# A change to a kernel

A Trainium2 kernel in Tile. Each change is traced through the code before it is run; then its result is given, and at the end why.

## The inputs

From the reference program:

~~~python
D_MODEL = 2048
BATCH = 1
SEQ = 256
DEPTH = 1
RET_HEADS = 8
RET_QK_DIM = 128
RET_V_DIM = 256
RET_CHUNK = 128
RET_ROPE_BASE = 10000.0
SWA_Q_HEADS = 32
SWA_KV_HEADS = 8
SWA_HEAD_DIM = 64
SWA_WINDOW = 128
SWA_BLOCK = 128
D_FF = 5632
NORM_EPS = 1e-6
NEG_INF = -1e30
RET_QK_W = RET_HEADS * RET_QK_DIM
RET_V_W = RET_HEADS * RET_V_DIM
SWA_Q_W = SWA_Q_HEADS * SWA_HEAD_DIM
SWA_KV_W = SWA_KV_HEADS * SWA_HEAD_DIM
IN_SIZES = [RET_QK_W, RET_QK_W, RET_V_W, RET_V_W, SWA_Q_W, SWA_KV_W, SWA_KV_W, D_MODEL, D_MODEL]
IN_WIDTH = sum(IN_SIZES)
IN_SPLITS = [int(v) for v in np.cumsum(IN_SIZES)[:-1]]
N_MOD = 9
kernel_name = 'hybrid_retention_swa_macaron_adaln'
_drawn_inputs = setup_inputs
def setup_inputs(seed: int = 0) -> dict:
    key = jax.random.key(seed)
    ks = jax.random.split(key, 18)
    f32 = jnp.float32
    D = D_MODEL
    def nrm(k, shape, scale):
        return jax.random.normal(k, shape, f32) * scale
    return {
        'x': nrm(ks[0], (BATCH, SEQ, D), 1.0),
        'c': nrm(ks[1], (BATCH, D), 1.0),
        'w_ada': nrm(ks[2], (DEPTH, D, N_MOD * D), 0.5 * D ** -0.5),
        'b_ada': nrm(ks[3], (DEPTH, N_MOD * D), 0.01),
        'norm_ffn1': 1.0 + nrm(ks[4], (DEPTH, D), 0.02),
        'w_ffn1_gu': nrm(ks[5], (DEPTH, D, 2 * D_FF), D ** -0.5),
        'w_ffn1_down': nrm(ks[6], (DEPTH, D_FF, D), D_FF ** -0.5),
        'norm_mix': 1.0 + nrm(ks[7], (DEPTH, D), 0.02),
        'w_in': nrm(ks[8], (DEPTH, D, IN_WIDTH), D ** -0.5),
        'w_ret_branch': nrm(ks[9], (DEPTH, RET_V_W, D), RET_V_W ** -0.5),
        'w_swa_branch': nrm(ks[10], (DEPTH, SWA_Q_W, D), SWA_Q_W ** -0.5),
        'w_out': nrm(ks[11], (DEPTH, D, D), D ** -0.5),
        'sinks': nrm(ks[12], (DEPTH, SWA_Q_HEADS), 1.0),
        'norm_ffn2': 1.0 + nrm(ks[13], (DEPTH, D), 0.02),
        'w_ffn2_gu': nrm(ks[14], (DEPTH, D, 2 * D_FF), D ** -0.5),
        'w_ffn2_down': nrm(ks[15], (DEPTH, D_FF, D), D_FF ** -0.5),
        'norm_final': 1.0 + nrm(ks[16], (D,), 0.02),
    }
def setup_inputs(seed=0):
    import zlib
    import numpy as np
    out = dict(_drawn_inputs(seed))
    spreads = {}
    factors = {'b_ada': 6.85,
     'norm_ffn1': 8.0,
     'norm_mix': 8.0,
     'sinks': 64.0,
     'norm_ffn2': 21.86,
     'norm_final': 8.57}
    for name, (base, spread) in spreads.items():
        noise = np.random.default_rng([zlib.crc32(name.encode()), seed]).standard_normal(out[name].shape)
        drawn = base * np.exp(spread * noise) if base else spread * noise
        out[name] = __import__('jax').numpy.asarray(drawn.astype(out[name].dtype))
    for name, factor in factors.items():
        out[name] = (out[name] * factor).astype(out[name].dtype)
    return out
~~~

## The kernel

This version passes the check below. Parts that the changes do not touch are left out, as marked.

~~~python
from contextlib import ExitStack
import numpy as np
import concourse.bass as bass
import concourse.tile as tile
from concourse import mybir
from concourse._compat import with_exitstack
F32 = mybir.dt.float32
F32R = mybir.dt.float32r
U16 = mybir.dt.uint16
AF = mybir.ActivationFunctionType
ALU = mybir.AluOpType
AX = mybir.AxisListType
PSUM = bass.MemoryType.PSUM
P = 128
S = 256
D = 2048
DFF = 5632
NT = S // P
KD = D // P
KF = DFF // P
CH = 512
KB = 4
EPS = 1e-6
RAWS = 4
EARLY = 8
RH, RDK, RDV = 8, 128, 256
QH, KVH, HD = 32, 8, 64
O_RQ, O_RK, O_RV, O_RG = 0, 1024, 2048, 4096
O_SQ, O_SK, O_SV, O_GR, O_GS = 6144, 8192, 8704, 9216, 11264
C_ID = 0
C_COS = C_ID + P
C_SIN = C_COS + NT * 64
C_MASK = C_SIN + NT * 64
C_DEC = C_MASK + 3 * P
C_END = C_DEC + RH * 2 * P
# ... lines 36 to 44 left out
    before = np.where(i[None, :] > i[:, None], 0.0, -1e30).astype(f)
    lg = np.log(1.0 - 2.0 ** (-5.0 - np.arange(RH, dtype=np.float64)))
    dq = i[None, :] - i[:, None]
    dec = np.zeros((P, RH, 2, P))
# ... lines 49 to 89 left out
):
# ... lines 91 to 93 left out
    one = ctx.enter_context(tc.tile_pool(name="one", bufs=1))
    raws = ctx.enter_context(tc.tile_pool(name="raws", bufs=RAWS))
    wsp = ctx.enter_context(tc.tile_pool(name="wsp", bufs=3))
    asp = ctx.enter_context(tc.tile_pool(name="asp", bufs=2))
    slots = ctx.enter_context(tc.tile_pool(name="slots", bufs=4))
    tmp = ctx.enter_context(tc.tile_pool(name="tmp", bufs=5))
    flat = ctx.enter_context(tc.tile_pool(name="flat", bufs=3))
    back = ctx.enter_context(tc.tile_pool(name="back", bufs=4))
    two = ctx.enter_context(tc.tile_pool(name="two", bufs=2))
    psa = ctx.enter_context(tc.tile_pool(name="psa", bufs=4, space=PSUM))
    psm = ctx.enter_context(tc.tile_pool(name="psm", bufs=2, space=PSUM))
    psd = ctx.enter_context(tc.tile_pool(name="psd", bufs=2, space=PSUM))
    uid = [0]
    def nm(s):
        uid[0] += 1
        return f"{s}_{uid[0]}"
    def acc_bank():
        return psa.tile([P, CH], F32, tag="acc", name=nm("pa"))
    def bank():
        return psm.tile([P, CH], F32, tag="ps", name=nm("ps"))
    def side_bank():
        return psd.tile([P, CH], F32, tag="pd", name=nm("pd"))
    def t512():
        return tmp.tile([P, CH], F32, tag="t512", name=nm("t"))
    def a512():
        return t512()
    def slot():
        return slots.tile([P, KD * S], F32, tag="slot", name=nm("slot"))
    def small(n, tag):
        return two.tile([P, n], F32, tag=tag, name=nm(tag))
    small_c = one.tile([P, C_DEC], F32, tag="small_c", name="small_c")
    ident = small_c[:, C_ID : C_ID + P]
    c_row = one.tile([P, D], F32, tag="row", name="c_row")[0:1, :]
# ... lines 127 to 129 left out
    def small_loads():
        nc.sync.dma_start(ident, consts[:, C_ID : C_ID + P])
        for i, src in enumerate((norm_ffn1, norm_mix, norm_ffn2)):
            nc.sync.dma_start(
                rows[i * KD : (i + 1) * KD, :P], src[0].rearrange("(k p) -> k p", p=P)
            )
        nc.sync.dma_start(rows[:, P : 2 * P], b_rows[:P])
        nc.sync.dma_start(rows[: 9 * KD - P, 2 * P : 3 * P], b_rows[P:])
    x_sb = one.tile([P, NT, D], F32, tag="x", name="x_sb")
    eps = one.tile([P, 1], F32, tag="eps", name="eps")
# ... lines 140 to 142 left out
    sink_b = one.tile([P, QH], F32, tag="sink", name="sink_b")
    cact = one.tile([P, D], F32, tag="cact", name="cact")
# ... lines 145 to 148 left out
    gains = one.tile([P, 3, KD], F32, tag="gains", name="gains")
    bcols = one.tile([P, 9, KD], F32, tag="bcols", name="bcols")
# ... lines 151 to 163 left out
    modc = one.tile([P, 9, KD], F32, tag="modc", name="modc")
    AQ = 4
    def ada_load(m, k, w, loads=1):
        src = w_ada[(m * KD + k) * P : (m * KD + k + 1) * P, :]
        for i in range(loads):
            at = slice(i * D // loads, (i + 1) * D // loads)
            nc.sync.dma_start(w[:, at], src[:, at])
    def ada_pass(k, w, sums, q, passes=AQ):
        at = slice(q * D // passes, (q + 1) * D // passes)
        nc.vector.tensor_tensor_reduce(
            out=w[:, at],
            in0=w[:, at],
            in1=cact[:, at],
            scale=1.0,
            scalar=0.0,
            op0=ALU.mult,
            op1=ALU.add,
            accum_out=sums[:, k, q : q + 1],
        )
    def ada_sums():
        return two.tile([P, KD, AQ], F32, tag="sums", name=nm("sums"))
    def ada_end(m, ks, sums, i=None, passes=AQ):
        dest = modc[:, m, ks]
        nc.vector.tensor_reduce(out=dest, in_=sums[:, ks, :passes], axis=AX.X, op=ALU.add)
        nc.vector.tensor_add(dest, dest, bcols[:, m, ks])
        if i is not None:
            nc.vector.tensor_mul(dest, dest, gains[:, i, ks])
    def raw_row():
        raw = raws.tile([P, KB, CH], F32, tag="raw", name=nm("raw"))
        return raw.rearrange("p k n -> p (k n)")
    def two_rows():
        both = slot()
        turn = [both[:, :D], both[:, D:]]
        def place():
            turn.append(turn.pop(0))
            return turn[-1]
        return place
    def conditioning(outputs, place, behind):
        tiles = [(m, k) for m, _, _ in outputs for k in range(KD)]
        held = {}
        step = 0
        for m, gain, row in outputs:
            sums = ada_sums()
            for k in range(KD):
                for q in range(AQ):
# ... lines 209 to 222 left out
                    yield
    def gate_out(m, row):
        ps = bank()
        nc.tensor.transpose(ps[:KD, :P], modc[:, m, :], ident)
        flat = t512()[:KD, :P]
        nc.scalar.mul(flat, ps[:KD, :P], row)
        nc.gpsimd.dma_start(gate_d[m // 3].rearrange("(k p) -> k p", p=P), flat)
    def gate_row():
        return one.tile([P, D], F32, tag="row", name=nm("row"))
    gate_d = [tc.dram_tile([D], F32, name=f"gate_d{i}") for i in range(3)]
    def gate_load(row, m):
        return nc.gpsimd.dma_start(row, gate_d[m // 3][None, :].broadcast_to([P, D]))
    pace = {"steps": iter(()), "rate": 0.0, "due": 0.0, "behind": None}
    def set_pace(outputs, halves, place, ahead):
        assert next(pace["steps"], None) is None
        pace["steps"] = conditioning(outputs, place, pace["behind"])
        pace["rate"] = len(outputs) * KD * AQ / halves
        pace["due"] = 0.0
        pace["ahead"] = ahead
    def tick():
        pace["due"] += pace["rate"]
        while pace["due"] >= 1.0:
            pace["due"] -= 1.0
            next(pace["steps"], None)
    turns = []
    def turn_step():
        for one_turn in list(turns):
            if next(one_turn, turns) is turns:
                turns.remove(one_turn)
    def soon(one_turn):
        next(one_turn)
        turns.append(one_turn)
    side = []
    def step():
        while side:
            try:
                next(side[0])
                break
            except StopIteration:
                side.pop(0)
    def load(w, kb, c0):
        raw = raws.tile([P, KB, CH], F32, tag="raw", name=nm("raw"))
        nc.sync.dma_start(
            raw,
            w[kb * KB * P : (kb + 1) * KB * P, c0 : c0 + CH].rearrange(
                "(k p) n -> p k n", p=P
            ),
        )
        return raw
    def products(banks, ah, al, wh, wl, starts, ends, halves=range(NT)):
        n = ah.shape[1]
        for j in range(n):
            first, last = starts and j == 0, ends and j == n - 1
            for t in halves:
                ts = slice(t * P, (t + 1) * P)
                ps = banks[t]
                nc.tensor.matmul(ps, ah[:, j, ts], wh[:, j, :], start=first, stop=False)
                nc.tensor.matmul(ps, al[:, j, ts], wh[:, j, :], start=False, stop=False)
                nc.tensor.matmul(ps, ah[:, j, ts], wl[:, j, :], start=False, stop=last)
    def split(pool, tag, src, n, hi_engine="act"):
        k = src.shape[1]
        hi = pool.tile([P, 2, n], F32R, tag=tag + "h", name=nm(tag + "h"))[:, :k, :]
        lo = pool.tile([P, 2, n], F32R, tag=tag + "l", name=nm(tag + "l"))[:, :k, :]
        cast.append(nc.scalar.copy(hi, src).ins)
        del cast[:-1]
        nc.vector.tensor_sub(lo, src, hi.bitcast(F32))
        return hi, lo
    cast = []
    def pair_tile():
        return asp.tile([P, 2, CH], F32, tag="a", name=nm("a"))
    class Held:
        def __init__(self):
            self.hi = one.tile([P, KD, S], F32R, tag="hh", name=nm("hh"))
            self.lo = one.tile([P, KD, S], F32R, tag="hl", name=nm("hl"))
        def pair(self, k2):
            return self.hi[:, 2 * k2 : 2 * k2 + 2, :], self.lo[:, 2 * k2 : 2 * k2 + 2, :]
    class Whole:
        def __init__(self, tiles):
            self.tiles = tiles
        def pair(self, k2, home=None):
            t = self.tiles[k2 * 2 // KD]
            j = (2 * k2) % KD
            v = t.rearrange("p (k s) -> p k s", s=S)[:, j : j + 2, :]
            if home is None:
                both = pair_tile()
                home = [both[:, i].bitcast(F32R) for i in range(2)]
            hi, lo = (one_half.rearrange("p (k s) -> p k s", k=2) for one_half in home)
            nc.scalar.copy(hi, v)
            nc.vector.tensor_sub(lo, v, hi.bitcast(F32))
            return hi, lo
    def gemm_part(act, w, col0s, banks, kb, KT, ahead=None):
        pairs = [act.pair(kb * 2 + h) for h in range(2)]
# ... lines 315 to 327 left out
    def gemm(act, w, col0s, KT=KD, ahead=None):
        banks = [[acc_bank() for _ in range(NT)] for _ in col0s]
        for kb in range(KT // KB):
            gemm_part(act, w, col0s, banks, kb, KT, None if kb else ahead)
            step()
        return banks
    def home_tile():
        return slots.tile([P, 2, KD * P], F32R, tag="slot", name=nm("home"))
    def views_of(home):
        return [home[:, i].rearrange("p (k n) -> p k n", n=CH) for i in range(2)]
    def home_views():
        return views_of(home_tile())
    def at_first_use(make):
        made = []
        def get():
            if not made:
                made.append(make())
            return made[0]
        return get
    def weight(w, kb, c0, home=None):
        raw = load(w, kb, c0)
        def part(h):
            src = raw[:, 2 * h : 2 * h + 2, :]
            if home is None:
                return split(wsp, "w", src, CH)
            hi, lo = (home[i][:, 2 * h : 2 * h + 2, :] for i in range(2))
            nc.scalar.copy(hi, src)
            nc.vector.tensor_sub(lo, src, hi.bitcast(F32))
            return hi, lo
        return part
    def weight_by_parts(w, kb, c0, home=None):
        raw = load(w, kb, c0)
        made = {}
        def high(h):
            if home is None:
                made[h] = [
                    wsp.tile([P, 2, CH], F32R, tag=tag, name=nm(tag)) for tag in ("wh", "wl")
                ]
            else:
                views = home()
                made[h] = [view[:, 2 * h : 2 * h + 2, :] for view in views]
            nc.scalar.copy(made[h][0], raw[:, 2 * h : 2 * h + 2, :])
        def low(h):
            hi, lo = made[h]
            pace["behind"] = nc.vector.tensor_sub(
                lo, raw[:, 2 * h : 2 * h + 2, :], hi.bitcast(F32)
            )
        return high, low, made
    def transpose_to(dest, src_of, n, ps=None):
        ps = ps or bank()
        for j in range(n):
            nc.tensor.transpose(ps[:, j * P : (j + 1) * P], src_of(j), ident)
        nc.any.tensor_copy(dest, ps[:, : n * P])
    def words(t):
        return t.bitcast(U16).rearrange("p (n i) -> p n i", i=2)
    def turn_by_dma(dest, src, pool=flat, tag="flat"):
        held = {}
        def apart():
            planes = pool.tile([P, CH], F32, tag=tag, name=nm("flat"))
            planes = planes.bitcast(U16).rearrange("p (i n) -> p i n", i=2)
            with tc.issue_after(cast[-1]):
                for i in range(2):
                    nc.scalar.copy(planes[:, i, :], words(src)[:, :, i])
            held["planes"] = planes
        def turn():
            turned = back.tile([P, 2, KB, P], U16, tag="back", name=nm("back"))
            nc.sync.dma_start_transpose(
                turned.rearrange("p i k n -> p (i k) n"),
                held["planes"].rearrange("p i n -> p (i n)"),
            )
            held["turned"] = turned
        into = dest.bitcast(U16).rearrange("p k (s i) -> p k s i", i=2)
        def together():
            with tc.issue_after(cast[-1]):
                for i in range(2):
                    nc.scalar.copy(into[:, :, :, i], held["turned"][:, i])
        return apart, turn, together
    def rsqrt(v, n):
        r = small(n, f"rs{n}")
        q = small(n, f"rq{n}")
        nc.scalar.activation(r, v, AF.Sqrt)
        nc.vector.reciprocal(r, r)
        nc.vector.tensor_mul(q, r, r)
        nc.vector.tensor_mul(q, q, v)
        nc.vector.tensor_scalar(
            out=q, in0=q, scalar1=-0.5, scalar2=1.5, op0=ALU.mult, op1=ALU.add
        )
        nc.vector.tensor_mul(r, r, q)
        return r
    def flat_tile():
        return flat.tile([P, CH], F32, tag="flat", name=nm("flat"))
    def square_sum(dest, src, unread=side_bank):
        nc.scalar.activation(unread(), src, AF.Square, accum_out=dest)
    def root_table():
        nc.scalar.activation(small(1, "root"), eps, AF.Abs_reciprocal_sqrt)
    def mean_of_three(ssq, t):
        b = small(1, "base")
        nc.vector.tensor_reduce(
            out=b, in_=ssq[:, t * 4 : t * 4 + 3], axis=AX.X, op=ALU.add
        )
        nc.vector.tensor_scalar(
            out=b, in0=b, scalar1=1.0 / D, scalar2=EPS, op0=ALU.mult, op1=ALU.add
        )
        return b
    HALF = -0.5
    class Root:
        def __init__(self, ssq, t):
            self.base = mean_of_three(ssq, t)
            self.last = ssq[:, t * 4 + 3 : t * 4 + 4]
            self.r, self.v, self.q = (small(1, tag) for tag in ("rs1", "var", "rq1"))
        def root(self):
            nc.scalar.activation(
                self.r, self.last, AF.Abs_reciprocal_sqrt, bias=self.base, scale=1.0 / D
            )
        def mean(self):
            nc.vector.tensor_scalar(
                out=self.v, in0=self.last, scalar1=1.0 / D, scalar2=self.base,
                op0=ALU.mult, op1=ALU.add,
            )
        def near(self):
            nc.vector.scalar_tensor_tensor(
                out=self.q, in0=self.v, scalar=self.r, in1=self.r, op0=ALU.mult, op1=ALU.mult
            )
        def nearer(self):
            nc.vector.scalar_tensor_tensor(
                out=self.r, in0=self.q, scalar=-3.0, in1=self.r, op0=ALU.add, op1=ALU.mult
            )
        def all(self):
            for piece in (self.root, self.mean, self.near, self.nearer):
                piece()
            return self.r
    def modulated(held, k, src, m_shift, act=False):
        h = t512()[:, :S]
        scale = modc[:, m_shift + 1, k : k + 1]
        shift = modc[:, m_shift, k : k + 1]
        if act:
            nc.scalar.activation(h, src, AF.Identity, bias=shift, scale=scale)
        else:
            nc.vector.tensor_scalar(
                out=h, in0=src, scalar1=scale, scalar2=shift, op0=ALU.mult, op1=ALU.add
            )
        nc.scalar.copy(held.hi[:, k, :], h)
        nc.vector.tensor_sub(held.lo[:, k, :], h, held.hi[:, k, :].bitcast(F32))
    def add_gated(bank, t, c0, gate, ssq):
        y = t512()
        xs = x_sb[:, t, c0 : c0 + CH]
        nc.vector.tensor_mul(y, bank, gate[:, c0 : c0 + CH])
        nc.vector.tensor_add(xs, xs, y)
        ci = c0 // CH
        square_sum(ssq[:, t * 4 + ci : t * 4 + ci + 1], xs)
    def later(work, then=None, quick=False):
        (a0, t0, m0), (a1, t1, m1) = work
        order = [a0, a1, None, None, None, t0, t1, None, m0]
        for f in order[:7] + order[7 + quick :]:
            yield
            if f is not None:
                f()
        m1()
        if then is not None:
            then()
    def later_by_pairs(work):
        for apart, _, _ in work:
            apart()
        for _ in range(5):
            yield
        for a in range(0, len(work), 2):
            for which in (1, 2):
                yield
                for parts in work[a : a + 2]:
                    parts[which]()
    def later_by_three(work):
        (a0, t0, m0), (a1, t1, m1), (a2, t2, m2), (a3, t3, m3) = work
        yield
        for fs in (
            (a0,), (a1,), (a2,), (), (t0, t1), (t2,), (a3,), (m0,), (m1,), (m2,), (), (t3,),
            (), (m3,),
        ):
            for f in fs:
                f()
            yield
    def later_at_once(work):
        for which, steps in enumerate((4, 1, 0)):
            for parts in work:
                parts[which]()
            for _ in range(steps):
                yield
    def swiglu_up(banks_g, banks_u, tiles, ci, parts=None, by_dma=False):
        k0 = ci * KB
        dest = tiles[k0 // KD].rearrange("p (k s) -> p k s", s=S)
        kk = k0 % KD
        work = []
# ... lines 519 to 535 left out
        if work:
            turns.append(later(work))
    def ffn_up(held, w, tiles, first, bg=None, turned=(), ahead=None):
        for ci in range(first, DFF // CH):
            bg = bg or gemm(held, w, [ci * CH])[0]
            bu = gemm(held, w, [DFF + ci * CH], ahead=ahead)[0]
            swiglu_up(bg, bu, tiles, ci, by_dma=ci in turned)
            bg = ahead = None
    ORDERED = {mybir.EngineType.PE, mybir.EngineType.DVE, mybir.EngineType.Activation}
    def spare_of(held):
        return [
            t[:, KD // 2 :, :].rearrange("p (k a) s -> p k (a s)", a=2)
            for t in (held.hi, held.lo)
        ]
    def down_product(act, w, gate, KT, spare, before, after):
# ... lines 551 to 560 left out
        with tc.manual_schedule(engines=ORDERED):
# ... lines 562 to 564 left out
            def place(kb, h):
                if kb >= a:
                    halves = home[:, (kb - a) * 2 + h].rearrange("p (i n) -> p i n", i=2)
                    return [halves[:, i] for i in range(2)]
                if kb == a - 1:
                    return None
                return [back.tile([P, CH], F32R, tag="back", name=nm("back")) for _ in range(2)]
# ... lines 572 to 585 left out
            def last(t, which):
                for kb, h, (wh, wl) in which:
                    products(
                        banks[1], *pairs[kb][h], wh, wl, kb + h == 0, kb == b and h == 1, [t]
                    )
# ... lines 591 to 596 left out
            def gated(t):
                y[t] = t512()
                nc.vector.tensor_mul(y[t], banks[1][t], gate[:, c0 : c0 + CH])
            def added(t):
                xs = x_sb[:, t, c0 : c0 + CH]
                nc.vector.tensor_add(xs, xs, y[t])
            def squared(t):
                square_sum(
                    ssq[:, t * 4 + 3 : t * 4 + 4], x_sb[:, t, c0 : c0 + CH], flat_tile
                )
# ... lines 607 to 611 left out
    ORDER = """
# ... lines 613 to 620 left out
    ON_ACT = (2, 3, 3, 3, 2, 3, 3, 3)
    def into_norm(m_shift, w, c0, c1):
# ... lines 623 to 625 left out
        parts = {}
        def before():
            wt = weight(w, 0, c0, home_views())
            for h in range(2):
                parts[0, h] = wt(h)
        def after(roots, adding, tail):
# ... lines 632 to 637 left out
            def norm(t, kb):
                xn[t, kb] = flat_tile()
                xs = x_sb[:, t, kb * CH : (kb + 1) * CH]
                nc.vector.tensor_scalar(
                    out=xn[t, kb], in0=xs, scalar1=roots[t].r, scalar2=HALF,
                    op0=ALU.mult, op1=ALU.mult,
                )
            def turn(t, kb):
                ps[t, kb] = bank(), side_bank()
                for j in range(KB):
                    js = slice(j * P, (j + 1) * P)
                    to = ps[t, kb][j >= ON_ACT[t * 4 + kb]]
                    nc.tensor.transpose(to[:, js], xn[t, kb][:, js], ident)
# ... lines 651 to 670 left out
            def of_held(t, kb):
                ks, ts = slice(kb * KB, (kb + 1) * KB), slice(t * P, (t + 1) * P)
                h4 = hs[t, kb].rearrange("p (k s) -> p k s", s=P)
                return h4, held.hi[:, ks, ts], held.lo[:, ks, ts]
            def high(t, kb):
                h4, hi, _ = of_held(t, kb)
                nc.scalar.copy(hi, h4)
            def low(t, kb):
                h4, hi, lo = of_held(t, kb)
                nc.vector.tensor_sub(lo, h4, hi.bitcast(F32))
            def head(t, kb, h):
                if not banks:
                    banks.extend(acc_bank() for _ in range(NT))
                k2 = kb * 2 + h
                products(
                    banks, *held.pair(k2), *parts[kb, h], k2 == 0, 2 * k2 + 2 == KD, [t]
                )
# ... lines 688 to 708 left out
    part = [slot() for _ in range(3)]
    tiles = [slot(), part[0]]
    ring = [tiles[0][:, :D], tiles[0][:, D:]]
    beside = [pair_tile() for _ in range(2)]
    behind = [[back.tile([P, CH], F32, tag="back", name=nm("back")) for _ in range(NT)] for _ in range(2)]
    def part_of(n):
        if n < 2:
            return behind[n]
        if n >= 14:
            return [beside[n - 14][:, t, :] for t in range(NT)]
        at = ((n - 2) % 4) * NT * CH
        return [part[(n - 2) // 4][:, at + t * CH : at + (t + 1) * CH] for t in range(NT)]
# ... lines 721 to 723 left out
    def place(m, k):
        if k < 1:
            rows_of[m, k] = raw_row()
        else:
            ring.append(ring.pop(0))
            rows_of[m, k] = ring[-1]
        ada_load(m, k, rows_of[m, k], 2 if k < 2 else 1)
# ... lines 731 to 760 left out
        for ci in range(4):
# ... lines 762 to 771 left out
    def load_blocks(n, ks):
        raw = raws.tile([P, KB, CH], F32, tag="raw", name=nm("raw"))
        c0 = (n % 2) * DFF + (n // 2) * CH
        nc.sync.dma_start(
            raw[:, : len(ks), :],
            gu[ks[0] * P : (ks[-1] + 1) * P, c0 : c0 + CH].rearrange("(k p) n -> p k n", p=P),
        )
        return raw
# ... lines 780 to 789 left out
        for raw, part in pieces:
# ... lines 791 to 804 left out
    def to_parts(n):
        for p, b in zip(part_of(n), banks.pop(n)):
            if n in moved:
                nc.vector.tensor_add(p, p, b)
            else:
                nc.scalar.copy(p, b)
        moved.add(n)
    ROWS_FFN1 = [(2, None, 0.5), (4, 1, None), (3, None, None)]
    row_ring = []
    def place_row():
        return row_ring[0]() if row_ring else raw_row()
    for _ in group(groups[0]):
        pass
    for g, ks in enumerate(groups):
# ... lines 819 to 825 left out
        for i, n in enumerate(order):
# ... lines 827 to 836 left out
            elif n % 2:
                swiglu_up(
                    banks.pop(n - 1),
                    banks.pop(n),
                    tiles,
                    n // 2,
# ... lines 843 to 845 left out
    gate = gate_row()
    tiles.append(slot())
    row_ring.append(two_rows())
    pace["rate"] = (192 - 32) / 117
    pace["ahead"] = AQ
    ffn_up(held, gu, tiles, EARLY, turned=range(EARLY, DFF // CH - 1))
    gate_in = gate_load(gate, 2)
    wi = w_in[0]
    held, head, ahead, *calls = into_norm(3, wi, O_SK, O_SV)
    down_product(Whole(tiles), dn, gate, KF, spare_of(held), *calls)
    dec = one.tile([P, D], F32, tag="row", name="dec")
    nc.gpsimd.dma_start(dec, consts[:, C_DEC:])
    set_pace([(7, 2, None), (6, None, None), (5, None, 1.0)], 262, raw_row, 2)
    def in_chunk(c0):
        return gemm(held, wi, [c0])[0]
    with tc.issue_after(gate_in.ins):
        nc.gpsimd.dma_start(small_c[:, C_COS:], consts[:, C_COS:C_DEC])
        nc.gpsimd.dma_start(sink_b, sinks.broadcast_to([P, QH]))
    kvs = slot()
    skt = kvs[:, : KVH * S].rearrange("p (h s) -> p h s", h=KVH)
    sv = kvs[:, KVH * S : KVH * S + NT * CH].rearrange("p (t n) -> p t n", t=NT)
    b = head
    work = []
    for t in range(NT):
        for g in range(2):
            kd = t512()
            nc.vector.tensor_copy(
                kd.rearrange("p (h a d) -> p h a d", h=4, a=2),
                b[t][:, g * 256 : (g + 1) * 256]
                .rearrange("p (h d) -> p h d", h=4)[:, :, None, :]
                .broadcast_to([P, 4, 2, HD]),
            )
            work.append(
                turn_by_dma(skt[:, g * 4 : g * 4 + 4, t * P : (t + 1) * P], kd)
            )
    turns.append(later_by_three(work))
    b = gemm(held, wi, [O_SV], ahead=ahead)[0]
    for t in range(NT):
        nc.any.tensor_copy(sv[:, t, :], b[t])
    qo = slot().rearrange("p (k s) -> p k s", s=S)
    mask = small_c[:, C_MASK : C_MASK + 3 * P]
    def window_weights(pair):
        kv = pair // 2
        lg = pair_tile()[:, :, : 3 * P]
        both = [side_bank() for _ in range(2)]
        halves = [slice(i * HD, (i + 1) * HD) for i in range(2)]
        with tc.high_priority(offset=300):
            for ps, hs in zip(both, halves):
                nc.tensor.matmul(
                    ps[:, :P], qo[hs, pair, :P], skt[hs, kv, :P], start=True, stop=True
                )
            for ps, hs in zip(both, halves):
                nc.tensor.matmul(
                    ps[:, P : 3 * P], qo[hs, pair, P:], skt[hs, kv, :], start=True, stop=True
                )
        for i, ps in enumerate(both):
            nc.vector.scalar_tensor_tensor(
                out=lg[:, i, :],
                in0=ps[:, : 3 * P],
                scalar=HD**-0.5,
                in1=mask,
                op0=ALU.mult,
                op1=ALU.add,
            )
        mx = small(4, "mx")
        m2 = mx.rearrange("p (t i) -> p t i", t=2)
        nc.vector.tensor_reduce(out=m2[:, 0, :], in_=lg[:, :, :P], axis=AX.X, op=ALU.max)
        nc.vector.tensor_reduce(out=m2[:, 1, :], in_=lg[:, :, P:], axis=AX.X, op=ALU.max)
        sb = sink_b[:, 2 * pair : 2 * pair + 2]
        nc.vector.tensor_tensor(
            out=m2, in0=m2, in1=sb[:, None, :].broadcast_to([P, 2, 2]), op=ALU.max
        )
        ng = small(4, "ng")
        nc.vector.tensor_scalar(out=ng, in0=mx, scalar1=-1.0, scalar2=None, op0=ALU.mult)
        se = small(4, "se")
        nc.vector.tensor_tensor(
            out=se.rearrange("p (t i) -> p t i", t=2),
            in0=ng.rearrange("p (t i) -> p t i", t=2),
            in1=sb[:, None, :].broadcast_to([P, 2, 2]),
            op=ALU.add,
        )
        nc.scalar.activation(se, se, AF.Exp)
        sm = small(4, "sm")
        for t in range(2):
            for i in range(2):
                seg = lg[:, i, :P] if t == 0 else lg[:, i, P:]
                z = 2 * t + i
                nc.scalar.activation(
                    seg, seg, AF.Exp, bias=ng[:, z : z + 1], accum_out=sm[:, z : z + 1]
                )
        nc.vector.tensor_add(sm, sm, se)
        nc.vector.reciprocal(sm, sm)
        for t in range(2):
            for i in range(2):
                seg = lg[:, i, :P] if t == 0 else lg[:, i, P:]
                z = 2 * t + i
                nc.vector.tensor_scalar(
                    out=seg, in0=seg, scalar1=sm[:, z : z + 1], scalar2=None, op0=ALU.mult
                )
        return lg
    def window_values(pair, lg):
        kv = pair // 2
        prs = []
        for i in range(2):
            pr = a512()
            transpose_to(
                pr[:, : 3 * P], lambda j: lg[:, i, j * P : (j + 1) * P], 3, bank()
            )
            prs.append(pr)
        po = bank()
        vs = slice(kv * HD, (kv + 1) * HD)
        halves = [slice(i * HD, (i + 1) * HD) for i in range(2)]
        with tc.high_priority(offset=300):
            for hs, pr in list(zip(halves, prs))[::-1]:
                nc.tensor.matmul(
                    po[hs, :P], sv[:, 0, vs], pr[:, :P], start=True, stop=True
                )
            for t in range(2):
                for hs, pr in list(zip(halves, prs))[::-1]:
                    nc.tensor.matmul(
                        po[hs, P:S],
                        sv[:, t, vs],
                        pr[:, (t + 1) * P : (t + 2) * P],
                        start=t == 0,
                        stop=t == 1,
                    )
        nc.any.tensor_copy(qo[:, pair, :], po[:, :S])
    before = []
    def window(pair):
        lg = window_weights(pair)
        yield
        if before:
            window_values(*before.pop())
        before.append((pair, lg))
        if pair == QH // 2 - 1:
            yield
            window_values(*before.pop())
        yield
    for ci in range(4):
        b = in_chunk(O_SQ + ci * CH)
        work = []
        for t in range(NT):
            u = t512()
            nc.any.tensor_copy(u, b[t])
            work.append(turn_by_dma(qo[:, ci * 4 : ci * 4 + 4, t * P : (t + 1) * P], u))
        pairs = range(ci * 4, ci * 4 + 4)
        soon(later(work, lambda pairs=pairs: side.extend(window(pair) for pair in pairs)))
    qk = slot().rearrange("p (a h s) -> p a h s", a=2, h=RH)
    kept = set()
    for a, off in ((0, O_RQ), (1, O_RK)):
        for ci in range(2):
            b = in_chunk(off + ci * CH)
            work = []
            for t in range(NT):
                u = t512()
                v = t512()
                p4 = b[t].rearrange("p (h a d) -> p h a d", h=4, a=2)
                u4 = u.rearrange("p (h a d) -> p h a d", h=4, a=2)
                v4 = v.rearrange("p (h a d) -> p h a d", h=4, a=2)
                cos = small_c[:, C_COS + t * 64 : C_COS + (t + 1) * 64]
                sin = small_c[:, C_SIN + t * 64 : C_SIN + (t + 1) * 64]
                nc.vector.tensor_mul(
                    u.rearrange("p (g d) -> p g d", d=64),
                    b[t].rearrange("p (g d) -> p g d", d=64),
                    cos[:, None, :].broadcast_to([P, 8, 64]),
                )
                for i in range(2):
                    nc.vector.tensor_mul(
                        v4[:, :, i, :],
                        p4[:, :, 1 - i, :],
                        sin[:, None, :].broadcast_to([P, 4, 64]),
                    )
                nc.vector.tensor_sub(u4[:, :, 0, :], u4[:, :, 0, :], v4[:, :, 0, :])
                nc.vector.tensor_add(u4[:, :, 1, :], u4[:, :, 1, :], v4[:, :, 1, :])
                work.append(
                    turn_by_dma(qk[:, a, ci * 4 : ci * 4 + 4, t * P : (t + 1) * P], u)
                )
            soon(later(work, lambda heads=(a, ci): kept.add(heads)))
    vo = slot().rearrange("p (t n) -> p t n", t=NT)
    def retention(h):
        assert {(0, h // 4), (1, h // 4)} <= kept
        ps = side_bank()
        nc.tensor.matmul(
            ps[:, :S], qk[:, 1, h, :P], qk[:, 0, h, :], start=True, stop=True
        )
        nc.tensor.matmul(
            ps[:, S : S + P], qk[:, 1, h, P:], qk[:, 0, h, P:], start=True, stop=True
        )
        sc = a512()
        dh = dec[:, h * S : (h + 1) * S]
        nc.vector.tensor_mul(sc[:, :S], ps[:, :S], dh)
        nc.vector.tensor_mul(sc[:, S : S + P], ps[:, S : S + P], dh[:, :P])
        yield
        hv = slice(h * RDV, (h + 1) * RDV)
        po = side_bank()
        nc.tensor.matmul(po[:, :RDV], sc[:, :P], vo[:, 0, hv], start=True, stop=True)
        nc.tensor.matmul(po[:, RDV:], sc[:, P:S], vo[:, 0, hv], start=True, stop=False)
        nc.tensor.matmul(
            po[:, RDV:], sc[:, S : S + P], vo[:, 1, hv], start=False, stop=True
        )
        v = small(NT, "rvar")
        junk = a512()
        for t in range(NT):
            nc.scalar.activation(
                junk[:, t * RDV : (t + 1) * RDV],
                po[:, t * RDV : (t + 1) * RDV],
                AF.Square,
                accum_out=v[:, t : t + 1],
            )
        nc.vector.tensor_scalar(
# ... lines 1056 to 1067 left out
    for ci in range(4):
# ... lines 1069 to 1072 left out
    def gates(p):
        sg = slot().rearrange("p (g i t n) -> p g i t n", g=2, i=2, t=NT)
        for g, off in ((0, O_GR), (1, O_GS)):
            for i in range(2):
                b = in_chunk(off + (2 * p + i) * CH)
                for t in range(NT):
                    nc.scalar.activation(sg[:, g, i, t, :], b[t], AF.Sigmoid)
        return sg
# ... lines 1081 to 1084 left out
    for ci in range(4):
        b = in_chunk(O_RG + ci * CH)
        work = []
# ... lines 1088 to 1092 left out
        soon(later(work, quick=ci == 3))
# ... lines 1094 to 1097 left out
    for p in range(2):
        sg = first if p == 0 else gates(p)
        c0s = [(2 * p + i) * CH for i in range(2)]
        for g, a, w in ((1, a_swa, w_swa_branch), (0, a_ret, w_ret_branch)):
            assert g == 1 or not turns
            banks = gemm(a, w[0], c0s)
            for i in range(2):
                for t in range(NT):
                    nc.vector.tensor_mul(sg[:, g, i, t, :], sg[:, g, i, t, :], banks[i][t])
        work = []
        for i in range(2):
            for t in range(NT):
                m = sg[:, 0, i, t, :]
                nc.vector.tensor_add(m, m, sg[:, 1, i, t, :])
                k0 = (2 * p + i) * KB
                dest = mt[:, k0 : k0 + KB, t * P : (t + 1) * P]
                if p == 0 or i == 1:
                    work.append(turn_by_dma(dest, m, tmp, "t512"))
                    continue
                transpose_to(dest, lambda j: m[:, j * P : (j + 1) * P], KB)
        soon(later_by_pairs(work) if p == 0 else later_at_once(work))
    gate_load(gate, 5)
    a_m = Whole([mt.rearrange("p k s -> p (k s)")])
    held, head, ahead, *calls = into_norm(6, w_ffn2_gu[0], 0, DFF)
    down_product(a_m, w_out[0], gate, KD, spare_of(held), *calls)
    gate = gate_row()
    tiles = [slot() for _ in range(3)]
    set_pace([(8, None, 0.5)], 160, raw_row, 2)
    ffn_up(held, w_ffn2_gu[0], tiles, 0, head, range(DFF // CH - 1), ahead)
    gf = one.tile([P, KD * S], F32, tag="hh", name="gf")[:, :D]
    spare = one.tile([P, 2, KD * P], F32R, tag="hl", name="spare")
    nc.gpsimd.dma_start(gf, norm_final[None, :].broadcast_to([P, D]))
    gate_load(gate, 8)
    def final(roots, adding, tail):
        for t in range(NT):
            o = [t512() for _ in range(4)]
            def scaled(ci):
                cs = slice(ci * CH, (ci + 1) * CH)
                if ci != 1:
                    nc.vector.tensor_mul(o[ci], x_sb[:, t, cs], gf[:, cs])
                else:
                    nc.vector.scalar_tensor_tensor(
                        out=o[ci], in0=x_sb[:, t, cs], scalar=HALF, in1=gf[:, cs],
                        op0=ALU.mult, op1=ALU.mult,
                    )
# ... lines 1143 to 1164 left out
_INS = [
# ... lines 1166 to 1183 left out
_OUTS = [((1, S, D), "float32")]
def kernel(**inputs):
# ... lines 1186 to 1195 left out
    for name, v in given.items():
        a = _np.ascontiguousarray(v)
        arrays[f"in_{name}_dram"] = a
        args.append(
            nc.dram_tensor(
# ... lines 1201 to 1203 left out
    for i, (shape, dtype) in enumerate(_OUTS):
        dt = _mybir.dt.from_np(_np.dtype(dtype))
        args.append(nc.dram_tensor(f"out_{i}_dram", shape, dt, kind="ExternalOutput").ap())
# ... lines 1207 to 1212 left out
~~~

## The check

Each version is built for the chip and then run in the instruction-level simulator with its race detector on. The run must end, and the outputs must be finite and agree with the reference within bounds. A version can fail by a data race, a semaphore race, a deadlock, NaN or inf, wrong values, a read of memory that it has not written, or a refusal by the build. The simulator fills memory that was never written with NaN and refuses most reads of bytes that still belong to an earlier tile. Tile gives a tile its slot at its first write; tiles of one tag take their slots in the order in which the code first writes them, while other ready work may be reordered; a deadlock over slots is found when the kernel is built.

## Change 1, to the kernel above

~~~diff
--- before.py
+++ after.py
@@ -285,9 +285,10 @@
         lo = pool.tile([P, 2, n], F32R, tag=tag + "l", name=nm(tag + "l"))[:, :k, :]
         cast.append(nc.scalar.copy(hi, src).ins)
         del cast[:-1]
-        nc.vector.tensor_sub(lo, src, hi.bitcast(F32))
+        low.append(nc.vector.tensor_sub(lo, src, hi.bitcast(F32)).ins)
+        del low[:-1]
         return hi, lo
-    cast = []
+    cast, low = [], []
     def pair_tile():
         return asp.tile([P, 2, CH], F32, tag="a", name=nm("a"))
     class Held:
@@ -853,9 +854,13 @@
     wi = w_in[0]
     held, head, ahead, *calls = into_norm(3, wi, O_SK, O_SV)
     down_product(Whole(tiles), dn, gate, KF, spare_of(held), *calls)
-    dec = one.tile([P, D], F32, tag="row", name="dec")
-    nc.gpsimd.dma_start(dec, consts[:, C_DEC:])
-    set_pace([(7, 2, None), (6, None, None), (5, None, 1.0)], 262, raw_row, 2)
+    x_d = tc.dram_tile([NT, P, D], F32, name="x_d")
+    for t in range(NT):
+        nc.gpsimd.dma_start(x_d[t], x_sb[:, t, :])
+    soft = one.tile([P, NT * D], F32, tag="x", name="soft")
+    planes_of = one.tile([P, D], F32, tag="row", name="planes_of")
+    RATE_SOFT, RATE_AFTER = 0.15, 0.98
+    set_pace([(7, 2, None), (6, None, None), (5, None, 1.0)], 192 / 0.98, raw_row, 2)
     def in_chunk(c0):
         return gemm(held, wi, [c0])[0]
     with tc.issue_after(gate_in.ins):
@@ -884,103 +889,126 @@
         nc.any.tensor_copy(sv[:, t, :], b[t])
     qo = slot().rearrange("p (k s) -> p k s", s=S)
     mask = small_c[:, C_MASK : C_MASK + 3 * P]
-    def window_weights(pair):
-        kv = pair // 2
-        lg = pair_tile()[:, :, : 3 * P]
-        both = [side_bank() for _ in range(2)]
-        halves = [slice(i * HD, (i + 1) * HD) for i in range(2)]
+    QUADS, HQ = QH // 4, 4
+    W3 = 3 * P
+    logits = soft[:, : HQ * W3].rearrange("p (h n) -> p h n", h=HQ)
+    turned_p = soft[:, HQ * W3 : 2 * HQ * W3].rearrange("p (h b q) -> p h b q", h=HQ, b=3)
+    planes = planes_of.bitcast(U16)[:, : 4 * HQ // 2 * W3].rearrange(
+        "p (a i n) -> p a i n", a=2, i=2
+    )
+    halves = [slice(i * HD, (i + 1) * HD) for i in range(2)]
+    asked, dec = set(), []
+    def quad_weights(g):
+        assert g // 2 in asked
+        late = [side_bank() for _ in range(2)]
+        early_q = [bank() for _ in range(2)]
         with tc.high_priority(offset=300):
-            for ps, hs in zip(both, halves):
-                nc.tensor.matmul(
-                    ps[:, :P], qo[hs, pair, :P], skt[hs, kv, :P], start=True, stop=True
+            for ps, qs, n in ((late, slice(P, S), S), (early_q, slice(0, P), P)):
+                for a in range(2):
+                    for i, hs in enumerate(halves):
+                        nc.tensor.matmul(
+                            ps[i][:, a * n : (a + 1) * n],
+                            qo[hs, 2 * g + a, qs], skt[hs, g, :n], start=True, stop=True,
+                        )
+        by_half = logits.rearrange("p (a i) n -> p a i n", a=2)
+        for ps, ns in ((late, slice(P, W3)), (early_q, slice(0, P))):
+            n = ns.stop - ns.start
+            for i in range(2):
+                nc.vector.scalar_tensor_tensor(
+                    out=by_half[:, :, i, ns],
+                    in0=ps[i][:, : 2 * n].rearrange("p (a n) -> p a n", a=2),
+                    scalar=HD**-0.5,
+                    in1=mask[:, None, ns].broadcast_to([P, 2, n]),
+                    op0=ALU.mult,
+                    op1=ALU.add,
                 )
-            for ps, hs in zip(both, halves):
-                nc.tensor.matmul(
-                    ps[:, P : 3 * P], qo[hs, pair, P:], skt[hs, kv, :], start=True, stop=True
-                )
-        for i, ps in enumerate(both):
-            nc.vector.scalar_tensor_tensor(
-                out=lg[:, i, :],
-                in0=ps[:, : 3 * P],
-                scalar=HD**-0.5,
-                in1=mask,
-                op0=ALU.mult,
-                op1=ALU.add,
-            )
-        mx = small(4, "mx")
-        m2 = mx.rearrange("p (t i) -> p t i", t=2)
-        nc.vector.tensor_reduce(out=m2[:, 0, :], in_=lg[:, :, :P], axis=AX.X, op=ALU.max)
-        nc.vector.tensor_reduce(out=m2[:, 1, :], in_=lg[:, :, P:], axis=AX.X, op=ALU.max)
-        sb = sink_b[:, 2 * pair : 2 * pair + 2]
-        nc.vector.tensor_tensor(
-            out=m2, in0=m2, in1=sb[:, None, :].broadcast_to([P, 2, 2]), op=ALU.max
-        )
-        ng = small(4, "ng")
+        mx, ng, se, sm = (small(2 * HQ, tag) for tag in ("mx", "ng", "se", "sm"))
+        m2, n2, s2 = (v.rearrange("p (t i) -> p t i", t=2) for v in (mx, ng, se))
+        parts_of = (logits[:, :, :P], logits[:, :, P:])
+        for t, of_t in enumerate(parts_of):
+            nc.vector.tensor_reduce(out=m2[:, t, :], in_=of_t, axis=AX.X, op=ALU.max)
+        sb = sink_b[:, HQ * g : HQ * (g + 1)][:, None, :].broadcast_to([P, 2, HQ])
+        nc.vector.tensor_tensor(out=m2, in0=m2, in1=sb, op=ALU.max)
         nc.vector.tensor_scalar(out=ng, in0=mx, scalar1=-1.0, scalar2=None, op0=ALU.mult)
-        se = small(4, "se")
-        nc.vector.tensor_tensor(
-            out=se.rearrange("p (t i) -> p t i", t=2),
-            in0=ng.rearrange("p (t i) -> p t i", t=2),
-            in1=sb[:, None, :].broadcast_to([P, 2, 2]),
-            op=ALU.add,
-        )
+        nc.vector.tensor_tensor(out=s2, in0=n2, in1=sb, op=ALU.add)
         nc.scalar.activation(se, se, AF.Exp)
-        sm = small(4, "sm")
-        for t in range(2):
-            for i in range(2):
-                seg = lg[:, i, :P] if t == 0 else lg[:, i, P:]
-                z = 2 * t + i
+        for t, of_t in enumerate(parts_of):
+            for i in range(HQ):
+                z = t * HQ + i
                 nc.scalar.activation(
-                    seg, seg, AF.Exp, bias=ng[:, z : z + 1], accum_out=sm[:, z : z + 1]
+                    of_t[:, i, :], of_t[:, i, :], AF.Exp,
+                    bias=ng[:, z : z + 1], accum_out=sm[:, z : z + 1],
                 )
         nc.vector.tensor_add(sm, sm, se)
         nc.vector.reciprocal(sm, sm)
-        for t in range(2):
-            for i in range(2):
-                seg = lg[:, i, :P] if t == 0 else lg[:, i, P:]
-                z = 2 * t + i
-                nc.vector.tensor_scalar(
-                    out=seg, in0=seg, scalar1=sm[:, z : z + 1], scalar2=None, op0=ALU.mult
-                )
-        return lg
-    def window_values(pair, lg):
-        kv = pair // 2
-        prs = []
-        for i in range(2):
-            pr = a512()
-            transpose_to(
-                pr[:, : 3 * P], lambda j: lg[:, i, j * P : (j + 1) * P], 3, bank()
-            )
-            prs.append(pr)
+        for t, of_t in enumerate(parts_of):
+            nc.vector.tensor_tensor(
+                out=of_t, in0=of_t,
+                in1=sm[:, t * HQ : (t + 1) * HQ][:, :, None].broadcast_to(
+                    [P, HQ, of_t.shape[2]]
+                ),
+                op=ALU.mult,
+            )
+    def quad_apart():
+        with tc.issue_after(cast[-1]):
+            for a in range(2):
+                src = logits[:, 2 * a : 2 * a + 2, :].rearrange("p h n -> p (h n)")
+                for i in range(2):
+                    nc.scalar.copy(planes[:, a, i, :], words(src)[:, :, i])
+    def quad_turn():
+        turned = [pair_tile() for _ in range(2)]
+        turned = [
+            t.rearrange("p i n -> p (i n)").bitcast(U16)[:, : 4 * W3] for t in turned
+        ]
+        for a in range(2):
+            nc.sync.dma_start_transpose(
+                turned[a].rearrange("p (k n) -> p k n", n=P),
+                planes[:, a].rearrange("p i n -> p (i n)"),
+            )
+        return turned
+    def quad_together(turned):
+        for a in range(2):
+            into = turned_p[:, 2 * a : 2 * a + 2].rearrange("p h b q -> p (h b q)")
+            with tc.issue_after(low[-1]):
+                for i in range(2):
+                    nc.vector.tensor_copy(
+                        words(into)[:, :, i], turned[a][:, i * 2 * W3 : (i + 1) * 2 * W3]
+                    )
+    def quad_values(g):
         po = bank()
-        vs = slice(kv * HD, (kv + 1) * HD)
-        halves = [slice(i * HD, (i + 1) * HD) for i in range(2)]
+        p4 = po.rearrange("p (a t q) -> p a t q", a=2, t=NT)
+        vs = slice(g * HD, (g + 1) * HD)
+        heads = turned_p.rearrange("p (a i) b q -> p a i b q", a=2)
         with tc.high_priority(offset=300):
-            for hs, pr in list(zip(halves, prs))[::-1]:
-                nc.tensor.matmul(
-                    po[hs, :P], sv[:, 0, vs], pr[:, :P], start=True, stop=True
-                )
-            for t in range(2):
-                for hs, pr in list(zip(halves, prs))[::-1]:
+            for t, blk, tv in ((0, 0, 0), (1, 1, 0), (1, 2, 1)):
+                for i in (1, 0):
                     nc.tensor.matmul(
-                        po[hs, P:S],
-                        sv[:, t, vs],
-                        pr[:, (t + 1) * P : (t + 2) * P],
-                        start=t == 0,
-                        stop=t == 1,
+                        p4[halves[i], :, t, :], sv[:, tv, vs], heads[:, :, i, blk, :],
+                        start=blk < 2, stop=blk != 1,
                     )
-        nc.any.tensor_copy(qo[:, pair, :], po[:, :S])
-    before = []
-    def window(pair):
-        lg = window_weights(pair)
-        yield
-        if before:
-            window_values(*before.pop())
-        before.append((pair, lg))
-        if pair == QH // 2 - 1:
+        nc.any.tensor_copy(
+            qo[:, 2 * g : 2 * g + 2, :].rearrange("p a s -> p (a s)"), po
+        )
+    def softmax_heads():
+        turned = {}
+        for at in range(4 * (QUADS + 1) + 1):
+            g, part = divmod(at, 4)
+            if part == 0:
+                if g >= 2:
+                    quad_values(g - 2)
+                if g < QUADS:
+                    quad_weights(g)
+            if part == 2 and g >= 1:
+                turned[g - 1] = quad_turn()
+            if part == 2 and g < QUADS:
+                quad_apart()
+            if part == 3 and g >= 1:
+                quad_together(turned.pop(g - 1))
+                if g == QUADS:
+                    dec.append(one.tile([P, D], F32, tag="row", name="dec"))
+                    nc.gpsimd.dma_start(dec[0], consts[:, C_DEC:])
             yield
-            window_values(*before.pop())
-        yield
+        pace["rate"] = RATE_AFTER
     for ci in range(4):
         b = in_chunk(O_SQ + ci * CH)
         work = []
@@ -988,8 +1016,12 @@
             u = t512()
             nc.any.tensor_copy(u, b[t])
             work.append(turn_by_dma(qo[:, ci * 4 : ci * 4 + 4, t * P : (t + 1) * P], u))
-        pairs = range(ci * 4, ci * 4 + 4)
-        soon(later(work, lambda pairs=pairs: side.extend(window(pair) for pair in pairs)))
+        def asking(ci=ci):
+            asked.add(ci)
+            if ci == 0:
+                pace["rate"] = RATE_SOFT
+                side.append(softmax_heads())
+        soon(later(work, asking))
     qk = slot().rearrange("p (a h s) -> p a h s", a=2, h=RH)
     kept = set()
     for a, off in ((0, O_RQ), (1, O_RK)):
@@ -1032,7 +1064,7 @@
             ps[:, S : S + P], qk[:, 1, h, P:], qk[:, 0, h, P:], start=True, stop=True
         )
         sc = a512()
-        dh = dec[:, h * S : (h + 1) * S]
+        dh = dec[0][:, h * S : (h + 1) * S]
         nc.vector.tensor_mul(sc[:, :S], ps[:, :S], dh)
         nc.vector.tensor_mul(sc[:, S : S + P], ps[:, S : S + P], dh[:, :P])
         yield
@@ -1117,6 +1149,9 @@
                 transpose_to(dest, lambda j: m[:, j * P : (j + 1) * P], KB)
         soon(later_by_pairs(work) if p == 0 else later_at_once(work))
     gate_load(gate, 5)
+    x_sb = one.tile([P, NT, D], F32, tag="x", name="x_sb")
+    for t in range(NT):
+        nc.gpsimd.dma_start(x_sb[:, t, :], x_d[t])
     a_m = Whole([mt.rearrange("p k s -> p (k s)")])
     held, head, ahead, *calls = into_norm(6, w_ffn2_gu[0], 0, DFF)
     down_product(a_m, w_out[0], gate, KD, spare_of(held), *calls)
~~~

### Trace

1. Hunks in order.
- `split` records its `tensor_sub` in `low`.
- After the first `down_product`, x goes to DRAM tile `x_d`. `soft` (4096 F32) takes tag "x" and `planes_of` takes tag "row"; the pace becomes 0.98.
- Pair windows become quads: 4 heads, 8 quads, using psd, psm, asp, `two`, `soft` and `planes_of`.
- `asking` starts one generator.
- `dec` becomes a list.
- `x_sb` is rebound and reloaded before the second `down_product`.

2. Names. `low.append` runs in `split`; the `def low` in `weight_by_parts` and the one in `into_norm` are local. Is `low[-1]` filled before `quad_together`? `part(h)` with `home is None` calls `split`, which fills `cast` and `low` together. How `gemm_part` calls it is left out, but `turn_by_dma` already takes `cast[-1]`, appended by the same function. `add_gated`, `added` and `squared` look `x_sb` up when called, so they see the rebound tile. The second tile repeats name "x_sb"; pool tiles default to the variable's name in loops, so repeated names are ordinary. A small doubt stays.

3. Tag "x" has one slot. First tile: the residual, whose visible last readers are the two stores into `x_d[t]`. Then `soft`, first written by the `scalar_tensor_tensor` of quad 0, and then the new `x_sb`, first written by `dma_start(x_sb[:, t, :], x_d[t])`. Release follows all accessors, and both t fill the tile. Could the reload beat the store in DRAM? `gate_d` uses the same tracked DRAM tiles, and the reload also needs the slot that `soft` got only after the stores finished. Ordered twice.

4. Sizes. `logits` is 4·384 = 1536, `turned_p` is 1536..3072, within 4096. `planes`: `4 * HQ // 2 * W3` = 3072 of 4096 u16, giving [P,2,2,768]. A pair tile is 1024 F32 = 2048 u16, of which 1536 are used. No overlap and no overrun.

5. PSUM of `quad_weights`. `late[i]` takes columns 0:256 and 256:512, exactly 2 KiB. Half i contracts partitions 64i..64i+63, so two row tiles are in flight. Do they share a bank? `ps[i]` gives each row tile its own bank, so the row-tile collision described on the Trainium skill's PSUM page does not arise. The second `start=True` in a bank clears bits only, and the first product is already complete. `early_q[i]` holds 2·128 columns in the same way. That is two psd and two psm tiles, each pool having two; every one is read immediately and needs no later tile for its release.

6. Logit indexing. `by_half[:, :, i, ns]` puts pair 2g+a, half i at head 2a+i. Sinks `HQ*g..` give 4g+2a+i, matching the old `2*pair+i`. KV head g equals old `pair // 2`. Mask columns 0:128 go to query tile 0 and 128:384 to tile 1, as before. `m2` is [P,2,4], and z = 4t+i matches `sm[:, t*HQ:...]`. The row maximum includes the sink, so Exp stays bounded. Operands: one PSUM input, the rest SBUF from partition 0, which is legal.

7. Quad transposition. `quad_apart` splits words into plane i: two heads × 3 blocks × 128 = 768. The source is [P,1536] and the destination [P,12,128]: 2-byte data, into SBUF, offset 0 in the pair tile, issued from SP. Plane 1's source offset is 3072 B, a multiple of 32. Does a second transposing stream appear? All visible transposes use `nc.sync`, so the cross-stream corruption on the Trainium skill's DMA page is not met. `quad_together` restores halves from `i*768`, and u16 values below 2^24 copy exactly through VectorE.

8. `quad_values`. Output `p4[halves[i], :, t, :]` is [64,2,128], lhsT [128,64], rhs [128,2,128], N=256. Order: block 0 (start, stop), block 1 (start), block 2 (accumulate). Does block 1's start spoil an open group? It clears the bank in its own two quadrants; there block 0 is finished, and block 1 re-sets the t=1 columns before block 2. The other half lies in other quadrants. The sum is right, and `po` laid out (a,t,q) matches `qo[:, 2g:2g+2, :]`.

9. Generator by hand. at=0: weights 0. at=2: apart 0. at=4: weights 1, after apart 0 read `logits`. at=6: turn 0, then apart 1 overwrites `planes` after that read. at=7: together 0. at=8: values 0, weights 2. at=11: together 1, after values 0. Middle, at=20: values 3, weights 5. Last: at=34 turn 7, at=35 together 7 and `dec`, at=36 values 7. `turned_p` is always read before its next write. Each overwrite is a tracked WAR.

10. Does `assert g // 2 in asked` hold? Quad g starts 4g steps after `asking(0)`; chunk g//2 is asked about one gemm, 4 steps, per chunk later. Quad 2 is at step 8 against about 4; quad 6 at 24 against about 12. Holds. `qo` pairs are overwritten by values g only after weights g.

11. Tag "row": gate, `planes_of`, `dec`. `dec` is created at at=35, after the last `quad_turn` read. `retention` reads `dec[0]`; if queued in `side` it comes after that generator. The queuing lines are left out, as is the gate row before `gate_load(gate, 5)`.

12. Asp slots: two tiles at part 2, read one step later. The roughly 37 steps (9¼ gemms) from late in the SQ chunks end in `Held` gemms, before any `Whole.pair` wants that tag.

13. Pace: 192 sub-steps are due before the next `set_pace` assert and `gate_load(gate, 5)`. Assuming two ticks per block, 25 single gemms give 200 and four double ones 64, so 264, agreeing with the old 262. New: 264·0.98 − 74·0.83 ≈ 197.3, against the old 193.5. It closes with a thin margin; the tick site is left out. Live raw rows are bounded by `ahead`, not by the rate.

14. Weighing. No certain fault found. The riskiest new access is the reuse of the residual's slot by `soft`; `nc.gpsimd.dma_start(x_d[t], x_sb[:, t, :])` with the single-slot tag closes it. Remaining risk is in unseen pacing and retention placement. The forecast is a pass.

Verdict before the run: it passes the check (chance of passing: 77 in 100).

### Result

The version passed the check.

## Why change 1 passed

A near version failed with a data race:

~~~text
PsumBankConflict: PSUM bank conflict (core 0): PE WRITE(ps_1226_6905) and the earlier PE WRITE(ps_1226_6905) both use PSUM bank 4, partitions 0-31, and nothing orders them: the earlier instruction is PE instruction #3776 and engine PE is only synchronized with PE instructions through #3763. PSUM collision: two Tensor Engine matmuls from different row tiles (stationary operands at SBUF partitions 0 and 64, tiling mode 64x128) write the same PSUM bank quadrant (partitions 0-127 and 0-127) without ordering. The PE array runs different row tiles of one tiling mode concurrently; on trn2 this is NRT error 1004 (PSUM_COLLISION) at 4 or more fp32 columns per matmul and silently wrong sums at 1-2 col [cut]
~~~

From that version to this one:

~~~diff
--- before.py
+++ after.py
@@ -902,32 +902,25 @@
         assert g // 2 in asked
         late = [side_bank() for _ in range(2)]
-        early_q = bank()
+        early_q = [bank() for _ in range(2)]
         with tc.high_priority(offset=300):
-            for a in range(2):
-                for i, hs in enumerate(halves):
-                    nc.tensor.matmul(
-                        early_q[:, (2 * a + i) * P : (2 * a + i + 1) * P],
-                        qo[hs, 2 * g + a, :P], skt[hs, g, :P], start=True, stop=True,
-                    )
-            for a in range(2):
-                for i, hs in enumerate(halves):
-                    nc.tensor.matmul(
-                        late[a][:, i * S : (i + 1) * S],
-                        qo[hs, 2 * g + a, P:], skt[hs, g, :], start=True, stop=True,
-                    )
-        for dest, ps, m in (
-            (logits[:, :, :P], early_q, mask[:, :P]),
-            (logits[:, :2, P:], late[0], mask[:, P:]),
-            (logits[:, 2:, P:], late[1], mask[:, P:]),
-        ):
-            h, n = dest.shape[1:]
-            nc.vector.scalar_tensor_tensor(
-                out=dest,
-                in0=ps.rearrange("p (h n) -> p h n", h=h),
-                scalar=HD**-0.5,
-                in1=m[:, None, :].broadcast_to([P, h, n]),
-                op0=ALU.mult,
-                op1=ALU.add,
-            )
+            for ps, qs, n in ((late, slice(P, S), S), (early_q, slice(0, P), P)):
+                for a in range(2):
+                    for i, hs in enumerate(halves):
+                        nc.tensor.matmul(
+                            ps[i][:, a * n : (a + 1) * n],
+                            qo[hs, 2 * g + a, qs], skt[hs, g, :n], start=True, stop=True,
+                        )
+        by_half = logits.rearrange("p (a i) n -> p a i n", a=2)
+        for ps, ns in ((late, slice(P, W3)), (early_q, slice(0, P))):
+            n = ns.stop - ns.start
+            for i in range(2):
+                nc.vector.scalar_tensor_tensor(
+                    out=by_half[:, :, i, ns],
+                    in0=ps[i][:, : 2 * n].rearrange("p (a n) -> p a n", a=2),
+                    scalar=HD**-0.5,
+                    in1=mask[:, None, ns].broadcast_to([P, 2, n]),
+                    op0=ALU.mult,
+                    op1=ALU.add,
+                )
         mx, ng, se, sm = (small(2 * HQ, tag) for tag in ("mx", "ng", "se", "sm"))
         m2, n2, s2 = (v.rearrange("p (t i) -> p t i", t=2) for v in (mx, ng, se))
~~~

The place most easily broken is `quad_weights`. Heads of half 0 contract partitions 0–63 and those of half 1 partitions 64–127, so their products come from two row tiles. The tensor engine may run different row tiles concurrently, and the skill's PSUM page forbids two of them in one bank × quadrant at once.

The line that keeps this right is `ps[i][:, a * n : (a + 1) * n]`. The half `i` picks the bank and the pair `a` only the columns, for `late` and for `early_q = [bank() for _ in range(2)]`. Two products that share a bank therefore use the same row tile.

The near version had `early_q = bank()` and wrote both halves into it at `(2 * a + i) * P`. Its message names one `ps_` tile, the name `bank()` gives, and stationary operands at partitions 0 and 64. That fits `early_q`, likely two of its neighbouring products. Its `late[a]` also mixed halves, at `i * S`; the message does not name that tile. Disjoint columns do not help, since the rule goes by bank and quadrant.

The removed pair code had the same protection: `for ps, hs in zip(both, halves)` gave each half its own side bank. The deciding rule stands both in the message and on the skill's PSUM page.

On a chip. No chip run of this version is shown, and a pass in the simulator leaves that open.

The trace in hindsight. The forecast was right. Step 5 decided it: "`ps[i]` gives each row tile its own bank" is exactly what the near version lacked. Step 14 ranks the reuse of the "x" slot as riskiest, though step 5 holds the point where the near version fell.

Step 7 is false in "Plane 1's source offset is 3072 B": plane i=1 begins 768 u16, or 1536 B, in; 3072 B is the source of the second turn, a=1. Both are multiples of 32.

Steps 2, 11, 12 and 13 rest in part on left-out lines or a guess (how `gemm_part` calls `split`, where retention is queued, when the generator starts, the tick site). The pass settles for the simulator the repeated "x_sb" name, the pace margin and the "row" slot order.

To carry over. When attention heads at SBUF partitions 0 and 64 are regrouped into shared PSUM tiles, check that no bank × quadrant receives products of one tiling mode from different row tiles without ordering, because disjoint columns in one bank do not separate them.
